# A change to a kernel

A Trainium2 kernel in raw Bass. Each change is traced through the code before it is run; then its result is given, and at the end why.

## The inputs

From the reference program:

~~~python
D_MODEL = 1024
BATCH = 1
SEQ = 256
DEPTH = 1
SSM_HEADS = 16
SSM_HEAD_DIM = 64
SSM_WIDTH = SSM_HEADS * SSM_HEAD_DIM
SSM_GROUPS = 2
SSM_STATE = 128
CONV_WIDTH = 4
CHUNK = 128
CONV_DIM = SSM_WIDTH + 2 * SSM_GROUPS * SSM_STATE
ATT_HEADS = 16
ATT_HEAD_DIM = 64
ATT_WIDTH = ATT_HEADS * ATT_HEAD_DIM
Q_BLOCK = 128
MIX_WIDTH = SSM_WIDTH + ATT_WIDTH
D_FF = 4 * D_MODEL
SPLITS = [SSM_WIDTH,
          SSM_WIDTH + CONV_DIM,
          SSM_WIDTH + CONV_DIM + SSM_HEADS,
          SSM_WIDTH + CONV_DIM + SSM_HEADS + ATT_WIDTH,
          SSM_WIDTH + CONV_DIM + SSM_HEADS + 2 * ATT_WIDTH,
          SSM_WIDTH + CONV_DIM + SSM_HEADS + 3 * ATT_WIDTH]
IN_COLS = SPLITS[-1] + ATT_HEADS
DEEPNORM_ALPHA = (2.0 * DEPTH) ** 0.25
DEEPNORM_BETA = (8.0 * DEPTH) ** -0.25
LN_EPS = 1e-5
RMS_EPS = 1e-5
DEPTH_2 = 2
N_MIXERS = 4
N_MEM = 256
EPS = 1e-6
NEG = -1e30
D_FF_2 = ((8 * D_MODEL // 3 + 255) // 256) * 256
POOL_WINDOWS = (2, 4, 8, 16)
NSA_HEADS = 16
def setup_inputs(seed=0):
    out = dict(first_inputs(seed))
    for name, value in second_inputs(seed + 1).items():
        if name != "x":
            out[name + "_2"] = value
    return out
def setup_inputs(seed=0):
    import zlib
    import numpy as np
    out = dict(_drawn_inputs(seed))
    spreads = {}
    factors = {'b_ada': 3.237,
     'conv_b': 8.0,
     'ssm_norm_w': 3.103,
     'attn_norm_w': 3.121,
     'ln1_b': 5.349,
     'ln2_b': 5.633,
     'ffn1_norm_2': 5.324,
     'mix_norm_2': 3.997,
     'xattn_norm_2': 8.0,
     'mem_norm_2': 8.0,
     'ffn2_norm_2': 6.377,
     'pool_b_2': 3.204,
     'nsa_cmp_pos_2': 2.68,
     'final_norm_2': 2.804}
    for name, (base, spread) in spreads.items():
        noise = np.random.default_rng([zlib.crc32(name.encode()), seed]).standard_normal(out[name].shape)
        drawn = base * np.exp(spread * noise) if base else spread * noise
        out[name] = __import__('jax').numpy.asarray(drawn.astype(out[name].dtype))
    for name, factor in factors.items():
        out[name] = (out[name] * factor).astype(out[name].dtype)
    return out
~~~

## The kernel

This version passes the check below. Parts that the changes do not touch are left out, as marked.

~~~python
from contextlib import ExitStack
import concourse.bass as bass
from concourse import mybir
F32 = mybir.dt.float32
F32R = mybir.dt.float32r
ACT = mybir.ActivationFunctionType
ALU = mybir.AluOpType
AX = mybir.AxisListType
P = 128
S = 256
D = 1024
KC = D // P
# ... lines 13 to 29 left out
_WIDTHS = [("b_ada", 48), ("conv_w", 48), ("conv_b", 12), ("ssm_w", 8), ("attn_w", 8),
           ("ln1_g", 8), ("ln1_b", 8), ("ln2_g", 8), ("ln2_b", 8), ("ffn1", 16), ("mix", 16),
           ("xattn", 16), ("mem", 16), ("ffn2", 16), ("pool_b", 8), ("pool_s", 8), ("final", 8),
# ... lines 33 to 49 left out
_FAMILIES = {
    "att": ([("fox", 32), ("xa0", 8), ("ns", 32), ("nw", 32), ("xa1", 8)],
            {k: None for k in ("qk", "l", "p", "tp", "pt", "pv")} | {"o": 4}),
    "res": ([("wout", 1), ("ln1", 1), ("ffout", 1), ("ln2", 1), ("f1out0", 1), ("pool", 1), ("xo0", 1),
             ("f2out0", 1), ("f1out1", 1), ("no", 1), ("xo1", 1), ("f2out1", 1)],
            {"hi": 8, "lo": 8, "sq": 8, "acc": 8, "mean": 1, "root": 1}),
    "ffn": ([("ffin", 16), ("f1in0", 22), ("f2in0", 22), ("f1in1", 22), ("f2in1", 22)],
            {k: None for k in ("sg", "h", "hi", "lo")}),
    "mix": ([("ssmt", 1), ("foxt", 1), ("xa0t", 1), ("nsat", 1), ("xa1t", 1)],
            {"y": 1, "tr": 4, "tev": 4, "hi": 8, "lo": 8}),
}
_ODD = {("wout", "hi"): 0, ("wout", "lo"): 0, ("wout", "sq"): 0,
        ("ln1", "sq"): 0, ("ln1", "acc"): 0, ("ln1", "mean"): 0, ("ln1", "root"): 0,
        ("ffout", "hi"): 0, ("ffout", "lo"): 0, ("ffout", "sq"): 0, ("ffin", "sg"): 0,
        ("f1out0", "hi"): 0, ("f1out0", "lo"): 0, ("f2out1", "hi"): 0, ("f2out1", "lo"): 0,
# ... lines 65 to 74 left out
        self.name, self.slots, self.size, self.n0, self.j0 = name, slots, size, n0, j0
# ... lines 76 to 85 left out
def build(nc, w, xT_d, memT_d, par_d, rows_d, cond_d, out_d):
# ... lines 87 to 90 left out
    with ctx:
        def sb(name, shape, dt=F32, stack=ctx):
            return stack.enter_context(nc.sbuf_tensor(name, shape, dt))
        def sem(name):
            return ctx.enter_context(nc.semaphore(name))
# ... lines 96 to 102 left out
        memN = sb("memN", [P, KC, S])
        par = sb("par", [P, NPAR])
        rows = sb("rows", [P, 64])
# ... lines 106 to 117 left out
        R = sb("R", [P, S])
# ... lines 119 to 132 left out
        tok = {n: sb("tok_" + n, [P, 2, 32]) for n in ("v", "mag", "e", "den", "y", "y2", "poly", "sp")}
# ... lines 134 to 156 left out
        cond = place("cond", [P, D], F32, 8)
# ... lines 158 to 161 left out
        T8 = place("T8", [P, KC, S], F32, 64)
# ... lines 163 to 170 left out
        mh = place("mh", [P, KC, S], F32R, 48)
        ml = place("ml", [P, KC, S], F32R, 56)
# ... lines 173 to 180 left out
        kT = place("kT", [P, KC, S], F32, 24)
        V = place("V", [P, 2, D], F32, 48)
        ks = place("ks", [P, 2, G_KV, S], F32, 24)
        kw = place("kw", [P, 2, G_KV, S], F32, 32)
        kz = [place(f"kz{b}", [P, KC, S], F32, (24, 56)[b]) for b in range(2)]
        vs = place("vs", [P, 2, 256], F32, 48)
        vw = place("vw", [P, 2, 256], F32, 50)
        Z = place("Z", [P, G_KV, S], F32, 52)
        bk = place("bk", [P, CMP_J, G_KV, NCMP], F32, 56)
        bk_hi = [place(f"bk_hi{b}", [P, CMP_J, 60], F32R, 60 + 8 * b) for b in range(2)]
        bk_lo = [place(f"bk_lo{b}", [P, CMP_J, 60], F32R, 64 + 8 * b) for b in range(2)]
        Xk = place("Xk", [P, KC, S], F32, 40)
        Xv = place("Xv", [P, 2, D], F32, 8)
        LC = place("LC", [P, 2, H * NCMP], F32, 52)
        HX = place("HX", [P, 2, HB], F32, 54)
        VB = place("VB", [P, 512], F32, 56)
        GH = [place(f"GH{b}", [GB, 256], F32, 58 + b) for b in range(2)]
        wa = place("wa", [P, KC, S], F32, 16)
        wb = place("wb", [P, KC, S], F32, 24)
        arena = sb("arena", [P, 80 * 256])
        def pb(name):
            return ctx.enter_context(nc.psum_tensor(name, [P, 512], F32))
        G = [pb(f"G{b}") for b in range(2)]
        L = [pb(f"L{b}") for b in range(2)]
        T = [pb(f"T{b}") for b in range(2)]
        O = [pb(f"O{b}") for b in range(2)]
        sems = {}
        def q(name):
            key = SHARED[name][0] if name in SHARED else name.replace(".", "_")
            if key not in sems:
                sems[key] = sem(key)
            return sems[key]
        def nth(name, count):
            return (SHARED[name][1] if name in SHARED else 0) + count
        s_load = [sem(f"s_load{b}") for b in range(RING)]
        s_hi = sem("s_hi")
        s_lo = sem("s_lo")
        s_mm = sem("s_mm")
        s_ev = [sem(f"s_ev{b}") for b in range(2)]
        s_in = sem("s_in")
        s_par = sem("s_par")
        s_spill = sem("s_spill")
        s_back = sem("s_back")
        s_out = sem("s_out")
        def mod_buffer(k):
            if k < MOD_FIRST:
                return mod_w[k % 4], (k % 4, 16 * (k // 4 + 1))
            k -= MOD_FIRST
            return mod_w2[k % 2], (4 + k % 2, 16 * (k // 2 + 1))
        beside_slots = {"fox": [("wouta", 0), ("wouta", 1), ("wouta", 2)],
                        "ns": [("xk1", 2), ("xk1", 3), ("xv1", 0)], "nw": [("xv1", 1), ("xv1", 2)]}
        def mem_out(name, slot):
            return Xk[:, 2 * slot:2 * slot + 2, :] if name == "xk1" else Xv[:, :, slot * 256:(slot + 1) * 256]
        def window_sums(own, eng, c0, c1, turns):
            src = T8
            for g, dst in enumerate(turns):
                w_, c = 1 << g, slice(max(c0, 2 * g), c1)
                own(eng.tensor_copy(dst[:, c, 0:w_], src[:, c, 0:w_]))
                own(eng.tensor_tensor(dst[:, c, w_:S], src[:, c, w_:S], src[:, c, 0:S - w_], ALU.add))
                src = dst
        def window_means(own, eng, g):
            dst, c = (wa, wb)[g % 2], slice(2 * g, 2 * g + 2)
            own(eng.tensor_tensor(dst[:, c, 0:16], dst[:, c, 0:16], bc(icnt[:, g, :].unsqueeze(1), [P, 2, 16]), ALU.mult))
            own(eng.tensor_scalar(dst[:, c, 16:S], dst[:, c, 16:S], 1.0 / (2 << g), None, ALU.mult))
            own(eng.tensor_tensor(dst[:, c, :], dst[:, c, :], T8[:, c, :], ALU.subtract))
        def xbc_slot(slot):
            return (slot + 4) % 6
        def pc(name, k=0):
            return par[:, COL[name] + k:COL[name] + k + 1]
        def bc(ap, shape):
            return ap.broadcast_to(shape)
        class Chain:
            def __init__(self, eng, name):
                self.eng, self.sem, self.n = eng, q(name), 0
            def __call__(self, ins):
                self.n += 1
                ins.then_inc(self.sem, 1)
                self.eng.wait_ge(self.sem, self.n)
        def taken(eng, j, i=0, groups=4):
            eng.wait_ge(s_ev[j % 2], j // 2 + 1 + i * (groups // 2))
        def all_taken(eng, j):
            for back in (1, 2):
                taken(eng, j - back)
        def tiles2(bank):
            return bank[:, :].rearrange("p (f c) -> p f c", f=2)
        def h8(ap):
            return ap.rearrange("p (h d) -> p h d", h=8)
        block = ctx.enter_context(nc.Block())
        @block.sync
# ... lines 270 to 277 stand in the diff
                    sp.wait_ge(s_mm, n - RING + 1 + i * RING)
                sp.dma_start(raw[n % RING][:, 0:s.size], w[s.name][slot + i * RING]).then_inc(s_load[n % RING], 16)
            for s in st.values():
                turns = s.slots // RING
                if s.name == "dtf":
                    all_taken(sp, st["xv0"].j0)
                    sp.dma_start(mem_kv[0], kT[:]).then_inc(s_spill, 16)
                if s.name == "xo0":
                    sp.wait_ge(s_mm, st["f1out0"].n0 + 16)
                    sp.wait_ge(s_spill, 32)
                    sp.dma_start(Xk[:], mem_kv[0]).then_inc(s_back, 16)
                    sp.dma_start(Xv[:], mem_kv[1]).then_inc(s_back, 16)
                if turns >= 2:
                    with sp.Fori(0, turns) as i:
                        for slot in range(RING):
# ... lines 293 to 298 stand in the diff
                        all_taken(sp, st["dtf"].j0)
                        sp.dma_start(mem_kv[1], V0[:]).then_inc(s_spill, 16)
            for ft in range(KC):
                sp.wait_ge(q("final"), ft + 1)
                sp.dma_start(out_d[:, ft, :], T8[:, ft, :]).then_inc(s_out, 16)
            sp.wait_ge(s_out, 16 * KC)
        @block.tensor
        def _(pe):
            mm = nc.tensor.matmul
            def mm3(out, l_hi, l_lo, r_hi, r_lo, start, stop):
                mm(out, l_hi, r_hi, start=start, stop=False)
                mm(out, l_hi, r_lo, start=False, stop=False)
                return mm(out, l_lo, r_hi, start=False, stop=stop)
            def slot_begins(s, slot, j, i, groups):
                pe.wait_ge(s_lo, s.n0 + slot + 1 + i * RING)
                if j is not None and j >= 2:
                    pe.wait_ge(s_ev[j % 2], j // 2 + i * (groups // 2))
            def gemm_a(s, slot, j, x_h, x_l, kn=KC, nf=2, k0=0, start=True, stop=True, cols=S,
                       ready=None, i=0, groups=4):
                n = s.n0 + slot
                slot_begins(s, slot, j if start else None, i, groups)
                wh = w_hi[n % RING][:, 0:kn * nf * P].rearrange("p (k f c) -> p k f c", k=kn, f=nf)
                wl = w_lo[n % RING][:, 0:kn * nf * P].rearrange("p (k f c) -> p k f c", k=kn, f=nf)
                for f in range(nf):
                    for k in range(kn):
                        if ready and f == 0:
                            pe.wait_ge(q(ready), nth(ready, k + 1))
                        last = mm3(G[j % 2][:, f * S:f * S + cols], wh[:, k, f, :], wl[:, k, f, :],
                                   x_h[:, k0 + k, 0:cols], x_l[:, k0 + k, 0:cols],
                                   start and k == 0, stop and k == kn - 1)
                last.then_inc(s_mm, 1)
            def gemm_b(s, slot, j, x_h, x_l, width=256, ready=None, k0=0):
                n = s.n0 + slot
                slot_begins(s, slot, j, 0, 4)
                wh = w_hi[n % RING][:, 0:KC * width].rearrange("p (k c) -> p k c", k=KC)
                wl = w_lo[n % RING][:, 0:KC * width].rearrange("p (k c) -> p k c", k=KC)
                for t in range(2):
                    for k in range(KC):
# ... lines 337 to 374 left out
            def mean8(name, bank, ready=None):
                for k in range(KC):
                    if ready:
                        pe.wait_ge(q(ready), k + 1)
                    last = mm(bank[:, 0:S], ones_d[:], T8[:, k, :], start=k == 0, stop=k == KC - 1)
# ... lines 380 to 429 left out
            pe.wait_ge(q("mem.acc"), 1)
            mm(L[1][:, 0:S], ones_d[:], T8[:, 0, :], start=True, stop=True).then_inc(q("mem.var"), 1)
            for slot in range(4):
                gemm_a(st["xk0"], slot, st["xk0"].j0 + slot, mh, ml, ready="mem0.lo" if slot == 0 else None)
            for slot in range(4):
                gemm_b(st["xv0"], slot, st["xv0"].j0 + slot, mh, ml)
            gemm_b(st["dtf"], 0, st["dtf"].j0, x_hi, x_lo, width=32, ready="h0.lo")
# ... lines 437 to 518 left out
            attention("fox", H, HD, lambda t: P * (t + 1), qk_fox, lambda h, c: V[:, c, h * HD:(h + 1) * HD],
                      lambda step: share("fox", step, hid_hi, hid_lo, ready="ssmt.lo"))
# ... lines 521 to 523 left out
            for slot in range(4):
                gemm_a(s, slot, s.j0 + slot, hid_hi, hid_lo, k0=8, ready="foxt.lo" if slot == 0 else None)
# ... lines 526 to 552 left out
            ffn_in(st["ffin"], "ln1.lo")
            ffn_out(st["ffout"], "ffin.lo", HID1, 2)
            mean("ffout", L[0])
            mean8("ffout", L[1], "ffout.sq8")
            def ffn(l, f, before):
                ffn_in(st[f"f{f}in{l}"], before + ".lo", lambda: mean(before, L[0]))
                ffn_out(st[f"f{f}out{l}"], f"f{f}in{l}.lo", HID2, 1)
            def xattn(l, before):
                name = f"xa{l}"
                j = {x: st[f"x{x}{l}"].j0 for x in "qo"}
                for slot in range(4):
                    gemm_a(st[f"xq{l}"], slot, j["q"] + slot, x_hi, x_lo,
                           ready=before + ".lo" if slot == 0 else None)
# ... lines 566 to 577 left out
                for slot in range(4):
                    gemm_a(st[f"xo{l}"], slot, j["o"] + slot, hid_hi, hid_lo,
                           ready=name + "t.lo" if slot == 0 else None)
# ... lines 581 to 584 left out
            for g in range(4):
                j = s.j0 + g
                pe.wait_ge(s_ev[j % 2], j // 2)
                pe.wait_ge(q("pmix.lo"), g + 1)
# ... lines 589 to 598 left out
            for slot in range(4):
                gemm_a(st["nq"], slot, st["nq"].j0 + slot, x_hi, x_lo,
                       ready="f1out1.lo" if slot == 0 else None)
# ... lines 602 to 619 left out
            gemm_a(st["xk1"], 0, st["xk1"].j0, x_hi, x_lo, ready="mem1.lo")
# ... lines 621 to 673 left out
            for slot in range(4):
                gemm_a(st["no"], slot, st["no"].j0 + slot, hid_hi, hid_lo,
                       ready="nsat.lo" if slot == 0 else None)
# ... lines 677 to 680 left out
        def _(act):
# ... lines 682 to 688 left out
            def splits_to(k):
                while at[0] <= min(k, len(split_order) - 1):
                    split(*split_order[at[0]])
                    at[0] += 1
# ... lines 693 to 708 left out
            def features_hi(name, chunk0, gain=None):
                for b in range(4):
                    act.wait_ge(q(name + ".tr"), nth(name + ".tr", b + 1))
                    for f in range(2):
                        ft = 2 * b + f
                        act_(hid_hi[:, chunk0 + ft, :], T[b % 2][:, f * S:(f + 1) * S], ACT.Copy,
                             scale=pc(gain, ft) if gain else 1.0).then_inc(q(name + ".hi"), 1)
# ... lines 716 to 746 left out
            def hi_and_squares(name, ft, gain, squares=True):
                if gain:
                    act_(x_hi[:, ft, :], X[:, ft, :], ACT.Copy, scale=pc(*gain(ft))).then_inc(q(name + ".hi"), 1)
                if squares:
                    act_(T8[:, ft, :], X[:, ft, :], ACT.Square).then_inc(q(name + ".sq"), 1)
            def residual(name, s, gain, nf, per):
                for g in range(KC // nf):
                    if s.name != "pool":
                        splits_to(s.n0 + g * per + per - 1 + AHEAD)
                    taken(act, s.j0 + g)
                    for f in range(nf):
                        hi_and_squares(name, g * nf + f, gain)
            def ffn_in(s, before, width, chunks):
                def slot_(slot, i=0):
                    j = s.j0 + slot
                    if chunks == 2:
                        result(s, slot, i)
                        act_(sg[slot % 2][:, :], G[j % 2][:, :], ACT.Relu).then_inc(s_ev[j % 2], 1)
                    else:
                        taken(act, j, i)
                        act_(sg[slot % 2][:, 0:S], gu[slot % 2][:, 0, :], ACT.Silu).then_inc(q(s.name + ".sg"), 1)
                    act.wait_ge(q(s.name + ".h"), nth(s.name + ".h", slot + 1 + i * RING))
                    c0 = chunks * slot + i * (chunks * RING)
                    act_(hid_hi[:, bass.ds(c0, chunks), :], hb[slot % 2][:, 0:width].rearrange("p (k c) -> p k c", k=chunks),
                         ACT.Copy).then_inc(q(s.name + ".hi"), 1)
                for slot in range(4):
                    splits_to(s.n0 + slot + AHEAD)
                    if slot == 0 and before:
                        root(before, L[0][:, 0:S], eps2)
                    slot_(slot)
                turns = (s.slots - AHEAD) // RING - 1
                with act.Fori(0, turns) as i:
                    for slot in range(4, 8):
                        split(s, slot + AHEAD, i)
                        slot_(slot, i)
                at[0] += turns * RING
                for slot in range(4 + 4 * turns, s.slots):
                    splits_to(s.n0 + slot + AHEAD)
                    slot_(slot)
# ... lines 786 to 798 stand in the diff
                act_(x_hi[:, ft, :], T8[:, ft, :], ACT.Copy).then_inc(q("h0.hi"), 1)
            copies(st["xv0"], lambda k: V0[:, :, k * 256:(k + 1) * 256])
            s = st["xbc"]
            def conv_silu(ft, count):
                act.wait_ge(q("ssm.cv"), count)
                act_(XB[:, ft, :], XB[:, ft, :], ACT.Silu).then_inc(q("ssm.conv"), 1)
            def exps():
                act.wait_ge(q("ssm.v"), 1)
                own(act_(tok["mag"][:], tok["v"][:], ACT.Abs))
                act_(tok["e"][:], tok["mag"][:], ACT.Exp, scale=-1.0).then_inc(q("ssm.exp"), 1)
                act_(negA[:], rows[:, 32:48], ACT.Exp).then_inc(q("ssm.exp"), 1)
            def z_silu(slot):
                z = st["z"]
                splits_to(z.n0 + slot + AHEAD)
                result(z, slot)
                if slot == 0:
                    act.wait_ge(s_spill, 32)
                act_(Zs[:, :, slot * 256:(slot + 1) * 256], tiles2(G[(z.j0 + slot) % 2]), ACT.Silu)\
                    .then_inc(s_ev[(z.j0 + slot) % 2], 1)
            splits_to(st["dtf"].n0 + AHEAD)
            act.wait_ge(q("ssm.pad"), 1)
            for slot in range(s.slots):
                splits_to(s.n0 + slot + AHEAD)
                result(s, slot)
                f0 = 2 * xbc_slot(slot)
                act_(CX[:, f0:f0 + 2, 3:3 + S], tiles2(G[(s.j0 + slot) % 2]), ACT.Copy)\
                    .then_inc(s_ev[(s.j0 + slot) % 2], 1)
                if slot:
                    f0 = 2 * xbc_slot(slot - 1)
                    conv_silu(f0, 2 * slot - 1)
                    conv_silu(f0 + 1, 2 * slot)
                if slot == 1:
                    exps()
            conv_silu(6, 11)
            conv_silu(7, 12)
            act.wait_ge(q("ssm.bt"), 1)
            act_(BT[:], L[0][:, 0:S].rearrange("p (g c) -> p g c", g=2), ACT.Copy).then_inc(q("ssm.bts"), 1)
            z_silu(0)
            for b in range(4):
                t, fh = divmod(b, 2)
                act.wait_ge(q("ssm.xtr"), b + 1)
                if b == 0:
                    act.wait_ge(s_spill, 16)
                act_(XsT[:, t, fh * 512:(fh + 1) * 512], T[b % 2][:, :], ACT.Copy).then_inc(q("ssm.xt"), 1)
                if b == 1:
                    z_silu(1)
            z_silu(2)
            z_silu(3)
# ... lines 847 to 879 left out
            row_squares("foxt", AO, T8[:, 0:4, :].rearrange("p a b -> p (a b)"))
            features_hi("foxt", 8, "attn_w")
            def layer_norm(name, s, after, nf, per):
# ... lines 883 to 887 left out
                for ft in range(KC):
                    act.wait_ge(q(name + ".cent"), ft + 1)
                    act_(T8[:, ft, :], X[:, ft, :], ACT.Square).then_inc(q(name + ".sq8"), 1)
# ... lines 891 to 894 left out
            def after1(ft):
                if ft == 0:
                    act.wait_ge(q("ln1.mod"), 1)
                act_(T8[:, ft, :], X[:, ft, :], ACT.Identity, bias=ln_mod[:, 1, ft:ft + 1], scale=ln_mod[:, 0, ft:ft + 1])\
                    .then_inc(q("ln1.t"), 1)
                act.wait_ge(q("ln1.t"), ft + 1)
                act_(x_hi[:, ft, :], T8[:, ft, :], ACT.Copy).then_inc(q("ln1.hi"), 1)
            def after2(ft):
                if ft % 2 == 0:
                    own(act_(X[:, ft, :], X[:, ft, :], ACT.Identity, bias=pc("ln2_b", ft), scale=pc("ln2_g", ft)))
# ... lines 905 to 926 left out
            for g in range(4):
                act.wait_ge(q(f"pmix.p{g}"), 1)
                src = (wa, wb)[g % 2]
                act_(x_hi[:, 2 * g:2 * g + 2, :], src[:, 2 * g:2 * g + 2, :], ACT.Copy).then_inc(q("pmix.hi"), 1)
# ... lines 931 to 974 left out
            for ft in range(KC):
                act_(x_hi[:, ft, :], memN[:, ft, :], ACT.Copy, scale=pc("mem", 8 + ft)).then_inc(q("mem1.hi"), 1)
# ... lines 977 to 1021 left out
        def _(dve):
# ... lines 1023 to 1025 left out
            def modulation_half(k, f):
# ... lines 1027 to 1030 left out
                last = v.tensor_tensor_reduce(out=part, in0=part, in1=cond[:], scale=1.0, scalar=0.0, op0=ALU.mult,
# ... lines 1032 to 1053 left out
            def split(s, slot, i=0):
                b = (s.n0 + slot) % RING
                dve.wait_ge(s_hi, s.n0 + slot + 1 + i * RING)
                v.tensor_tensor(w_lo[b][:, 0:s.size], raw[b][:, 0:s.size], w_hi[b][:, 0:s.size].bitcast(F32),
                                ALU.subtract).then_inc(s_lo, 1)
            def splits_to(k):
                while at[0] <= min(k, len(split_order) - 1):
                    split(*split_order[at[0]])
                    at[0] += 1
# ... lines 1063 to 1067 left out
            def inverse(name):
                dve.wait_ge(q(name + ".root"), nth(name + ".root", 1))
                own(v.reciprocal(R[:], Rs[:]))
# ... lines 1071 to 1076 left out
            def features_lo(name, chunk0, gain=None):
                for b in range(4):
                    dve.wait_ge(q(name + ".hi"), nth(name + ".hi", 2 * b + 2))
                    for f in range(2):
                        ft = 2 * b + f
                        v.scalar_tensor_tensor(hid_lo[:, chunk0 + ft, :], T[b % 2][:, f * S:(f + 1) * S],
                                               pc(gain, ft) if gain else 1.0, hid_hi[:, chunk0 + ft, :].bitcast(F32),
                                               ALU.mult, ALU.subtract).then_inc(q(name + ".lo"), 1)
                    dve.wait_ge(q(name + ".lo"), nth(name + ".lo", 2 * b + 2))
                    dve.nop().then_inc(q(name + ".tev"), 1)
            def beside(attention_name, step):
                turn, part = divmod(step, SHARE)
                slots = beside_slots[attention_name]
                if turn < len(slots) and part >= 4:
# ... lines 1091 to 1096 left out
                    last = v.tensor_tensor(w_lo[n % RING][:, c], raw[n % RING][:, c], w_hi[n % RING][:, c].bitcast(F32),
                                           ALU.subtract)
# ... lines 1099 to 1143 left out
            def residual(name, s, nf, per, factor, gain):
                def lo(ft):
                    dve.wait_ge(q(name + ".hi"), nth(name + ".hi", ft + 1))
                    v.scalar_tensor_tensor(x_lo[:, ft, :], X[:, ft, :], pc(*gain(ft)), x_hi[:, ft, :].bitcast(F32),
                                           ALU.mult, ALU.subtract).then_inc(q(name + ".lo"), 1)
                for g in range(KC // nf):
# ... lines 1150 to 1164 left out
                    if gain and g:
                        for f in range(nf):
                            lo((g - 1) * nf + f)
                if gain:
                    for f in range(nf):
                        lo(KC - nf + f)
            def ffn_in(s, before, width, chunks):
                def lo(slot, i=0):
                    dve.wait_ge(q(s.name + ".hi"), nth(s.name + ".hi", slot + 1 + i * RING))
                    c0 = chunks * slot + i * (chunks * RING)
                    v.tensor_tensor(hid_lo[:, bass.ds(c0, chunks), :],
                                    hb[slot % 2][:, 0:width].rearrange("p (k c) -> p k c", k=chunks),
                                    hid_hi[:, bass.ds(c0, chunks), :].bitcast(F32), ALU.subtract)\
                        .then_inc(q(s.name + ".lo"), 1)
                def slot_(slot, split_ahead, i=0):
                    j = s.j0 + slot
                    if chunks == 1:
                        result(s, slot, i)
                        v.tensor_tensor(gu[slot % 2][:], tiles2(G[j % 2]), bc(R[:].unsqueeze(1), [P, 2, S]), ALU.mult)\
                            .then_inc(s_ev[j % 2], 1)
                        split_ahead()
                    if slot:
                        lo(slot - 1, i)
                    if chunks == 1:
                        dve.wait_ge(q(s.name + ".sg"), nth(s.name + ".sg", slot + 1 + i * RING))
                        taken(dve, j, i)
                        other = gu[slot % 2][:, 1, :]
                    else:
                        taken(dve, j, i)
                        other = sg[slot % 2][:, 0:width]
                    v.tensor_tensor(hb[slot % 2][:, 0:width], sg[slot % 2][:, 0:width], other, ALU.mult)\
                        .then_inc(q(s.name + ".h"), 1)
                    if chunks == 2:
                        split_ahead()
                for slot in range(4):
                    if slot == 0 and before:
                        inverse(before)
                    slot_(slot, lambda: splits_to(s.n0 + slot + AHEAD))
                turns = (s.slots - AHEAD) // RING - 1
                with dve.Fori(0, turns) as i:
                    for slot in range(4, 8):
                        slot_(slot, lambda: split(s, slot + AHEAD, i), i)
                at[0] += turns * RING
                for slot in range(4 + 4 * turns, s.slots):
                    slot_(slot, lambda: splits_to(s.n0 + slot + AHEAD))
                lo(s.slots - 1)
            dve.wait_ge(q("consts"), 1)
            own(v.reciprocal(icnt[:], icnt[:]))
            dve.wait_ge(q("mem.sq"), 1)
# ... lines 1214 to 1230 stand in the diff
            own(v.tensor_tensor(memN[:], memN[:], bc(R[:].unsqueeze(1), [P, KC, S]), ALU.mult))
            own(v.tensor_tensor(pool_bs[:], par[:, COL["pool_b"]:COL["pool_b"] + 8],
                                par[:, COL["pool_s"]:COL["pool_s"] + 8], ALU.mult))
            for slot in range(4):
                modulations_to(2 * slot + 2)
                splits_to(slot + AHEAD)
            biased(0, 16)
            dve.wait_ge(s_in, 16)
            for ft in range(KC + 1):
                if ft < KC:
                    v.tensor_scalar(T8[:, ft, :], X[:, ft, :], mod1[:, 8 + ft:9 + ft], mod[:, ft:ft + 1],
                                    ALU.mult, ALU.add).then_inc(q("h0.t"), 1)
                if ft:
                    dve.wait_ge(q("h0.hi"), ft)
                    v.tensor_tensor(x_lo[:, ft - 1, :], T8[:, ft - 1, :], x_hi[:, ft - 1, :].bitcast(F32),
                                    ALU.subtract).then_inc(q("h0.lo"), 1)
            splits_over(st["xv0"])
            s = st["dtf"]
            splits_to(s.n0 + AHEAD)
            result(s, 0)
            t32 = lambda c0: bc(rows[:, c0:c0 + 32].unsqueeze(1), [P, 2, 32])
            v.tensor_tensor(tok["v"][:], G[s.j0 % 2][:, 0:64].rearrange("p (t c) -> p t c", t=2), t32(0), ALU.add)\
                .then_inc(s_ev[s.j0 % 2], 1)
            taken(dve, s.j0)
            v.tensor_scalar(tok["v"][:, :, 16:32], tok["v"][:, :, 16:32], -1.0, None, ALU.mult).then_inc(q("ssm.v"), 1)
            def steps_and_gates():
                dve.wait_ge(q("ssm.exp"), 2)
                own(v.tensor_scalar(tok["den"][:], tok["e"][:], 2.0, None, ALU.add))
                own(v.reciprocal(tok["y"][:], tok["den"][:]))
                own(v.tensor_tensor(tok["y"][:], tok["y"][:], tok["e"][:], ALU.mult))
                own(v.tensor_tensor(tok["y2"][:], tok["y"][:], tok["y"][:], ALU.mult))
                own(v.tensor_scalar(tok["poly"][:], tok["y2"][:], 2.0 / 17, 2.0 / 15, ALU.mult, ALU.add))
                for k in (13, 11, 9, 7, 5, 3, 1):
                    own(v.tensor_tensor(tok["poly"][:], tok["poly"][:], tok["y2"][:], ALU.mult))
                    own(v.tensor_scalar(tok["poly"][:], tok["poly"][:], 2.0 / k, None, ALU.add))
                own(v.tensor_tensor(tok["poly"][:], tok["poly"][:], tok["y"][:], ALU.mult))
                own(v.scalar_tensor_tensor(tok["sp"][:], tok["v"][:], 0.0, tok["poly"][:], ALU.max, ALU.add))
                own(v.tensor_copy(dt_t[:], tok["sp"][:, :, 0:16]))
                own(v.tensor_scalar(lf[:], tok["sp"][:, :, 16:32], -1.0, None, ALU.mult))
                own(v.tensor_scalar(negA[:], negA[:], -1.0, None, ALU.mult))
                v.tensor_tensor(a_t[:], dt_t[:], bc(negA[:].unsqueeze(1), [P, 2, H]), ALU.mult).then_inc(q("ssm.a"), 1)
            s = st["xbc"]
            for slot in range(s.slots):
                splits_to(s.n0 + slot + AHEAD)
                taken(dve, s.j0 + slot)
                for ft in (2 * xbc_slot(slot), 2 * xbc_slot(slot) + 1):
                    own(v.tensor_scalar(XB[:, ft, :], CX[:, ft, 3:3 + S], pc("conv_w", 36 + ft), pc("conv_b", ft),
                                        ALU.mult, ALU.add))
                    for k in (2, 1, 0):
                        last = v.scalar_tensor_tensor(XB[:, ft, :], CX[:, ft, k:k + S], pc("conv_w", 12 * k + ft),
                                                      XB[:, ft, :], ALU.mult, ALU.add)
                        if k:
                            own(last)
                    last.then_inc(q("ssm.cv"), 1)
                if slot == 1:
                    steps_and_gates()
            heads8 = lambda ap: bc(ap.unsqueeze(2), [P, 8, HD])
            dve.wait_ge(q("ssm.cb"), 1)
            v.tensor_tensor(CB[:], O[0][:, :].rearrange("p (k c) -> p k c", k=4), bc(U[:].unsqueeze(1), [P, 4, P]),
                            ALU.mult).then_inc(q("ssm.cbm"), 1)
            for b in range(4):
                t, fh = divmod(b, 2)
# ... lines 1293 to 1300 left out
            for u in range(9):
# ... lines 1302 to 1305 left out
                if u and u % 2 == 0:
# ... lines 1307 to 1312 left out
                    if c == 1:
                        dve.wait_ge(q("ssm.off"), g + 1)
                        tmp = T8[:, 0:2, :].rearrange("p a b -> p (a b)")
# ... lines 1316 to 1346 left out
            def layer_norm(name, s, gate0, nf, per):
# ... lines 1348 to 1353 left out
                for ft in range(KC):
                    v.tensor_tensor(X[:, ft, :], X[:, ft, :], L[0][:, 0:S], ALU.subtract).then_inc(q(name + ".cent"), 1)
                dve.wait_ge(q(name + ".cent"), KC)
                inverse(name)
            def normalised(name, ft):
                v.tensor_tensor(X[:, ft, :], X[:, ft, :], R[:], ALU.mult).then_inc(q(name + ".xn"), 1)
# ... lines 1360 to 1366 left out
            for ft in range(KC):
                dve.wait_ge(q("ln1.hi"), nth("ln1.hi", ft + 1))
                v.tensor_tensor(x_lo[:, ft, :], T8[:, ft, :], x_hi[:, ft, :].bitcast(F32), ALU.subtract)\
                    .then_inc(q("ln1.lo"), 1)
            for ft in range(KC):
                last = v.tensor_scalar(X[:, ft, :], X[:, ft, :], pc("ln1_g", ft), pc("ln1_b", ft), ALU.mult, ALU.add)
# ... lines 1373 to 1378 left out
            for ft in range(0, KC, 2):
                dve.wait_ge(q("ffout.xn"), ft + 2)
                v.tensor_scalar(X[:, ft + 1, :], X[:, ft + 1, :], pc("ln2_g", ft + 1), pc("ln2_b", ft + 1),
                                ALU.mult, ALU.add).then_inc(q("ln2.odd"), 1)
            for ft in range(KC):
                dve.wait_ge(q("ln2.hi"), nth("ln2.hi", ft + 1))
                v.scalar_tensor_tensor(x_lo[:, ft, :], X[:, ft, :], pc("ffn1", ft), x_hi[:, ft, :].bitcast(F32),
                                       ALU.mult, ALU.subtract).then_inc(q("ln2.lo"), 1)
            def scaled_queries(s, scale, before):
                for slot in range(4):
# ... lines 1389 to 1393 left out
                    v.scalar_tensor_tensor(qT[:, 2 * slot:2 * slot + 2, :], tiles2(G[j % 2]), scale,
                                           bc(R[:].unsqueeze(1), [P, 2, S]), ALU.mult, ALU.mult).then_inc(s_ev[j % 2], 1)
# ... lines 1396 to 1407 left out
            for ft in range(KC):
                v.scalar_tensor_tensor(T8[:, ft, :], X[:, ft, :], pc("mix", ft), R[:], ALU.mult, ALU.mult)\
# ... lines 1410 to 1416 left out
            for g, src in enumerate((wa, wb, wa, wb)):
                c = slice(2 * g, 2 * g + 2)
                dve.wait_ge(q("pmix.hi"), g + 1)
                v.tensor_tensor(x_lo[:, c, :], src[:, c, :], x_hi[:, c, :].bitcast(F32), ALU.subtract)\
                    .then_inc(q("pmix.lo"), 1)
            dve.wait_ge(q("pmix.x"), KC)
            residual("pool", st["pool"], 2, 0, lambda ft: pc("pool_s", ft), lambda ft: ("xattn", ft))
# ... lines 1424 to 1431 left out
            def scaled_keys(s, turn):
# ... lines 1433 to 1435 left out
                v.tensor_tensor(gu[turn % 2][:], tiles2(G[s.j0 % 2]), bc(R[:].unsqueeze(1), [P, 2, S]), ALU.mult)\
                    .then_inc(s_ev[s.j0 % 2], 1)
            for b, name in enumerate(("nkc", "nvc")):
# ... lines 1439 to 1450 left out
                v.tensor_tensor(bk_lo[b][:], bk[:].rearrange("p j g n -> p j (g n)"), bk_hi[b][:].bitcast(F32),
                                ALU.subtract).then_inc(q("nsa.bk"), 1)
# ... lines 1453 to 1457 left out
            for ft in range(KC):
                dve.wait_ge(q("mem1.hi"), ft + 1)
                v.scalar_tensor_tensor(x_lo[:, ft, :], memN[:, ft, :], pc("mem", 8 + ft), x_hi[:, ft, :].bitcast(F32),
                                       ALU.mult, ALU.subtract).then_inc(q("mem1.lo"), 1)
# ... lines 1462 to 1480 left out
            for t in range(2):
# ... lines 1482 to 1485 left out
                v.tensor_tensor(heads(LC[:, t, :]), heads(LC[:, t, :]), each(wc[:, t, :]), ALU.subtract)\
# ... lines 1487 to 1515 left out
            for ft in range(KC):
                v.scalar_tensor_tensor(T8[:, ft, :], X[:, ft, :], pc("final", ft), R[:], ALU.mult, ALU.mult)\
                    .then_inc(q("final"), 1)
        @block.gpsimd
        def _(pool):
# ... lines 1521 to 1534 left out
            def load_modulation(k):
                w_, load = mod_buffer(k)
                if MOD_FIRST > k >= 4:
                    pool.wait_ge(q("ada"), k - 3)
                if k >= MOD_FIRST + 2:
                    pool.wait_ge(q("ada"), k - 1)
                g_.dma_start(w_[:], w["ada"][k]).then_inc(q(f"ada_load{load[0]}"), 16)
            for t_, x_ in ((ones_d, 1.0 / D), (ones, 1.0), (zero, 0.0), (eps1, EPS1), (eps2, EPS2), (ident, 0.0),
                           (U, 1.0), (SG, 1.0), (mask, 0.0), (vis, 1.0), (own_rows, 1.0), (cmask, 0.0), (KD, 0.0)):
                last = g_.memset(t_[:], x_)
            own(last)
            select(ident[:], [[-1, P]], 1, ALU.not_equal, 1.0)
            select(U[:], [[1, P]], -1, ALU.is_ge, 0.0)
            select(SG[:, P:2 * P], [[-1, P]], 1, ALU.is_gt, 0.0)
            select(mask[:, P:2 * P], [[-1, P]], 1, ALU.is_ge, NEG)
            select(vis[:], [[0, 1]], 1, ALU.is_ge, 0.0, base=-31)
            for t in range(2):
                select(cmask[:, t, :], [[-16, NCMP]], 1, ALU.is_ge, NEG, base=P * t - 31)
            select(own_rows[:], [[-NCMP, 8]], 1, ALU.is_ge, 0.0)
            select(own_rows[:], [[NCMP, 8]], -1, ALU.is_ge, 0.0, base=NCMP - 1)
            own(g_.iota(icnt[:, 3, :], [[1, 16]], base=1, channel_multiplier=0, allow_small_or_imprecise_dtypes=True))
            for g in range(4):
                last = g_.tensor_scalar(icnt[:, g, :], icnt[:, 3, :], float(2 << g), None, ALU.min)
            own(last)
            g_.nop().then_inc(q("consts"), 1)
            for k in range(MOD_FIRST):
                pool.wait_ge(s_load[min(k, 2) + 1], 16)
                load_modulation(k)
            pool.wait_ge(q("ada"), MOD_FIRST)
            own(g_.memset(CX[:, :, 0:3], 0.0))
            g_.nop().then_inc(q("ssm.pad"), 1)
            pool.wait_ge(q("ssm.a"), 1)
            for u in range(8):
                c, g, hq = u // 4, u // 2 % 2, u % 2
                if u >= 2:
                    pool.wait_ge(q("ssm.seg"), u - 1)
                g_.tensor_tensor(AS[u % 2][:], bc(SG[:, P:2 * P].unsqueeze(1), [P, 4, P]),
                                 bc(a_t[:, c, 8 * g + 4 * hq:8 * g + 4 * hq + 4].unsqueeze(2), [P, 4, P]), ALU.mult)\
                    .then_inc(q("ssm.as"), 1)
                if u == 1:
                    pool.wait_ge(q("ssm.xt"), 4)
                    for t in range(2):
                        last = g_.tensor_tensor(Y[:, t, :].rearrange("p (h d) -> p h d", h=H),
                                                XsT[:, t, :].rearrange("p (h d) -> p h d", h=H),
                                                bc(rows[:, 48:64].unsqueeze(2), [P, H, HD]), ALU.mult)
                    last.then_inc(q("ssm.dx"), 1)
            def scaled_masks(h):
                g_.tensor_scalar(RB[h % 2][:, 0:P], SG[:, P:2 * P], lf[:, 0, h:h + 1], None, ALU.mult)
                g_.tensor_scalar(RB[h % 2][:, P:3 * P], SG[:, :], lf[:, 1, h:h + 1], None, ALU.mult)\
                    .then_inc(q("fox.rb"), 1)
            pool.wait_ge(q("ssmt.in"), 1)
            for k in range(MOD_FIRST, 20):
                if k == MOD_FIRST + 2:
                    zeros("fox", kz[0], kz[1])
                if k == 18:
                    scaled_masks(0)
                    scaled_masks(1)
                load_modulation(k)
            for h in range(2, H):
                if h in (4, 6, 8, 11):
                    load_modulation({4: 20, 6: 21, 8: 22, 11: 23}[h])
                pool.wait_ge(q("fox.qk"), nth("fox.qk", 2 * h - 2))
                scaled_masks(h)
            def sums(name, src, event, count=lambda k: k + 1):
                for ft in range(KC):
                    event(ft)
                    if ft == 0:
                        ins = g_.tensor_copy(acc[:], src[:, 0, :])
                    else:
                        pool.wait_ge(q(name + ".acc"), nth(name + ".acc", ft))
                        ins = g_.tensor_tensor(acc[:], acc[:], src[:, ft, :], ALU.add)
                    ins.then_inc(q(name + ".acc"), 1)
            def squares(name):
                sums(name, T8, lambda ft: pool.wait_ge(q(name + ".sq"), nth(name + ".sq", ft + 1)))
            sums("wout", X, lambda ft: taken(pool, st["woutb"].j0 + ft // 2))
            sums("ffout", X, lambda ft: taken(pool, st["ffout"].j0 + ft))
            squares("ln2")
            squares("f1out0")
            pool.wait_ge(q("f1out0.acc"), nth("f1out0.acc", KC))
            pool.wait_ge(q("pmix.h"), 4)
            window_sums(own, g_, 0, 4, (wa, wb))
            for g in range(2):
# ... lines 1617 to 1660 left out
def lay_out(x):
# ... lines 1662 to 1694 left out
    parts = {"b_ada": _cols(g("b_ada")),
# ... lines 1696 to 1699 left out
             "xattn": _cols(g("xattn_norm_2")), "mem": _cols(g("mem_norm_2")), "ffn2": _cols(g("ffn2_norm_2")),
# ... lines 1701 to 1705 left out
    rows = np.concatenate([g("dt_bias")[0], g("f_bias")[0], g("a_log")[0], g("d_skip")[0]])
    rows = np.ascontiguousarray(np.broadcast_to(rows, (P, 64)))
    cond = np.ascontiguousarray(np.broadcast_to(g("c"), (P, D)))
    return out, _features(g("x")[0]), _features(g("mem_2")[0]), par, rows, cond
def kernel(**inputs):
# ... lines 1711 to 1713 left out
    streams, x, mem, par, rows, cond = lay_out(inputs)
# ... lines 1715 to 1720 left out
    args = [given(n, a) for n, a in (("xT", x), ("memT", mem), ("par_in", par), ("rows_in", rows),
                                 ("cond_in", cond))]
# ... lines 1723 to 1726 left out
~~~

## The check

Each version is built for the chip and then run in the instruction-level simulator with its race detector on. The run must end, and the outputs must be finite and agree with the reference within bounds. A version can fail by a data race, a semaphore race, a deadlock, NaN or inf, wrong values, a read of memory that it has not written, or a refusal by the build. The simulator fills memory that was never written with NaN and refuses most reads of bytes that still belong to an earlier tile. The race detector takes semaphore waits and drains, with what follows from them, as order. Queue order serves between TensorE's matmuls and transposes, except in the row-tile case below; on another engine it does not order a compute instruction's write after an earlier compute instruction's read, whatever the distance. It also counts as data races, when nothing orders them, two engines on one PSUM bank and 32-partition quadrant, reads included; two matmuls from different row tiles of one tiling mode into one bank and quadrant; and two Pool instructions in which different Q7 cores both read or both write the same 16 partitions, the cores being counted from each operand's start partition. A wait on an engine's compute instruction covers its earlier compute instructions. Most reads of SBUF or PSUM bytes last written under another tensor's name are refused, padding included.

## Change 1, to the kernel above

~~~diff
--- before.py
+++ after.py
@@ -270,8 +270,6 @@
         def _(sp):
             sp.dma_start(memN[:], memT_d).then_inc(q("mem_in"), 16)
             sp.dma_start(par[:], par_d).then_inc(s_par, 16)
-            sp.dma_start(rows[:], rows_d).then_inc(s_par, 16)
-            sp.dma_start(cond[:], cond_d).then_inc(q("cond_in"), 16)
             def load(s, slot, i=0):
                 n = s.n0 + slot
                 if n >= RING:
@@ -293,6 +291,9 @@
                             load(s, slot, i)
                 for slot in range(turns * RING if turns >= 2 else 0, s.slots):
                     load(s, slot)
+                    if s.n0 + slot == 1:
+                        sp.dma_start(rows[:], rows_d).then_inc(s_par, 16)
+                        sp.dma_start(cond[:], cond_d).then_inc(q("cond_in"), 16)
                     if s.n0 + slot == 3:
                         sp.dma_start(X[:], xT_d).then_inc(s_in, 16)
                     if s.name == "xbc" and slot == 4:
@@ -786,13 +787,14 @@
             act.wait_ge(q("mem_in"), 16)
             act_(T8[:], memN[:], ACT.Square).then_inc(q("mem.sq"), 1)
             act.wait_ge(q("consts"), 1)
-            act.wait_ge(s_par, 32)
             root("mem", L[1][:, 0:S], eps2, ".var")
-            act.wait_ge(q("cond_in"), 16)
-            act_(cond[:], cond[:], ACT.Silu).then_inc(q("cact"), 1)
+            splits_to(0)
             for ft in range(KC):
                 act.wait_ge(q("mem0.t"), ft + 1)
                 act_(mh[:, ft, :], T8[:, ft, :], ACT.Copy).then_inc(q("mem0.hi"), 1)
+            splits_to(1)
+            act.wait_ge(q("cond_in"), 16)
+            act_(cond[:], cond[:], ACT.Silu).then_inc(q("cact"), 1)
             copies(st["xk0"], lambda k: kT[:, 2 * k:2 * k + 2, :])
             for ft in range(KC):
                 act.wait_ge(q("h0.t"), ft + 1)
@@ -1214,17 +1216,17 @@
             for half in (4, 2):
                 own(v.tensor_tensor(T8[:, 0:half, :], T8[:, 0:half, :], T8[:, half:2 * half, :], ALU.add))
             v.tensor_tensor(T8[:, 0, :], T8[:, 0, :], T8[:, 1, :], ALU.add).then_inc(q("mem.acc"), 1)
-            dve.wait_ge(s_par, 32)
+            dve.wait_ge(s_par, 16)
             dve.wait_ge(q("mem.root"), 1)
             own(v.reciprocal(R[:], Rs[:]))
-            for ft in range(KC + 1):
-                if ft < KC:
-                    v.scalar_tensor_tensor(T8[:, ft, :], memN[:, ft, :], pc("mem", ft), R[:], ALU.mult, ALU.mult)\
-                        .then_inc(q("mem0.t"), 1)
-                if ft:
-                    dve.wait_ge(q("mem0.hi"), ft)
-                    v.tensor_tensor(ml[:, ft - 1, :], T8[:, ft - 1, :], mh[:, ft - 1, :].bitcast(F32),
-                                    ALU.subtract).then_inc(q("mem0.lo"), 1)
+            for ft in range(KC):
+                v.scalar_tensor_tensor(T8[:, ft, :], memN[:, ft, :], pc("mem", ft), R[:], ALU.mult, ALU.mult)\
+                    .then_inc(q("mem0.t"), 1)
+            splits_to(0)
+            for ft in range(KC):
+                dve.wait_ge(q("mem0.hi"), ft + 1)
+                v.tensor_tensor(ml[:, ft, :], T8[:, ft, :], mh[:, ft, :].bitcast(F32), ALU.subtract)\
+                    .then_inc(q("mem0.lo"), 1)
             splits_to(1)
             dve.wait_ge(q("cact"), 1)
             dve.wait_ge(q("mem0.t"), KC)
~~~

### Trace

1. The hunks in order.
- Sync, head: the DMAs `rows` (`s_par`, +16) and `cond` (`cond_in`, +16) leave the top of the queue.
- Sync, load loop: the same two DMAs return after the load with `s.n0 + slot == 1`.
- Scalar: `act.wait_ge(s_par, 32)` goes; `splits_to(0)` and `splits_to(1)` are placed around the `mem0.hi` copies; the `cond` Silu moves behind them. Touches `raw`, `w_hi`, `s_hi`, `mh`, T8, `cond`, `cact`.
- Vector: `wait_ge(s_par, 32)` becomes 16; the interleaved loop becomes eight `mem0.t` writes, `splits_to(0)`, then eight `mem0.lo` subtractions into `ml`.

2. Sync order after the change: memN (`mem_in`), par (`s_par` +16), load 0 (`s_load[0]`), load 1 (`s_load[1]`), rows (`s_par` +16), cond (`cond_in` +16), load 2, load 3, X (`s_in`). `load` waits only under `if n >= RING`. The value of RING is in left-out lines, but the gpsimd wait `s_load[min(k, 2) + 1]` indexes up to 3, so RING is at least 4 and loads 0 and 1 wait on nothing. The rows DMA is therefore issued with no wait after the par DMA; both may be in flight together.

3. Are the moved DMAs sure to be issued? The condition sits in the non-Fori loop. The first stream is `xk0`, whose four slots are run with `for slot in range(4)`, and s_load[1..3] are used at once. If `turns` is 1 for it, `range(0, s.slots)` runs slot 1 and the condition holds once. The existing line for `s.n0 + slot == 3` issues X from the same loop, and `s_in` is waited for by the Vector engine, so slots 1 and 3 of that stream both pass here. Closed.

4. Can the new splits deadlock? Scalar: `mem.sq`, root, `splits_to(0)`, which splits weight 0 after its load and raises `s_hi` to 1 (body left out, but the Vector half waits `s_hi >= n0 + slot + 1`). Then the copies wait `mem0.t` 1..8. Vector: root, reciprocal, `mem0.t` 1..8 with no wait inside, then split 0 waiting `s_hi >= 1`, then `mem0.hi` 1..8. Scalar's split 0 depends on the load alone and comes before the copies; Vector's writes of T8 depend on no copy. Next, Vector's `splits_to(1)` needs `s_hi >= 2`, given by Scalar's `splits_to(1)` after copy 8, which needs `mem0.t >= 8`, already given. No cycle.

5. Does the deferred Silu of `cond` starve anything? Scalar waits `cond_in >= 16`; Sync issues cond without waiting on Scalar. Vector waits `cact >= 1` only after its own `splits_to(1)`. Gpsimd's modulation loads wait on `s_load[1]` to `s_load[3]` and `ada`. `cond_in` has a single DMA shown, so 16 names that DMA alone. Closed by `act.wait_ge(q("cond_in"), 16)` before the Silu.

6. Data of the split loop. Vector writes T8[:, 0..7] and raises `mem0.t`; Scalar copy ft waits `ft + 1` and writes `mh[:, ft]`; Vector's subtraction ft waits `mem0.hi >= ft + 1`. First trip: hi >= 1, ml[0]. Middle, ft = 4: hi >= 5. Last, ft = 7: hi >= 8. T8 is read back by Vector after its own writes, which Scalar's copy has waited for, so the chain `mem0.t` then `mem0.hi` orders it. `ml` totals eight `mem0.lo`, as the matmul's `ready="mem0.lo"` uses. T8 from the halving adds: the mean matmul over T8[:, 0] finishes before `mem.var`, and then root, and Vector waits `mem.root`, before the write. Closed.

7. Who now orders `par`? The first reader is `pc("mem", ft)` on Vector, behind `dve.wait_ge(s_par, 16)`. Par adds 16 and rows adds 16 on the same `s_par`. Before the change the wait was 32, which needs every increment of both. With 16, which increments meet it? Nothing makes the rows DMA wait until Vector has passed this wait (step 2). The Trainium skill's DMA page says that a DMA runs on up to 16 engines finishing independently, each posting +1, and that with two DMAs in flight on one semaphore a wait can pass before the first has landed, because the second's early completions fill the count. It also says completion is not FIFO per issuing engine. So 16 may be, say, 12 from par and 4 from rows, or all from rows. Does Vector's earlier path establish par? `mem.sq` rests on `mem_in`, `consts` on gpsimd, `mem.root` on these; none waits on par. Nor does that path wait for load 1. The wait can be met by different increments: a semaphore race.

8. Is a shared DMA count with a low wait used elsewhere safely? `s_spill` has 16 and 32 waits. On Scalar, `z_silu(0)` waits 32 before the loop whose `b == 0` waits 16, so that lower wait decides nothing. It does not excuse step 7, where 16 is the only threshold.

9. Who orders `rows`? Readers: Vector's `t32(0)` at dtf, Scalar's `negA` from `rows[:, 32:48]`, gpsimd's `rows[:, 48:64]`. Previously both `s_par >= 32` waits covered them. After the change no printed wait reaches 32. `cond_in >= 16` and `s_in >= 16` belong to later DMAs on the same issuing queue. Helper bodies such as `biased` are left out; on the printed lines no wait on `s_par` that needs the rows DMA comes before the read of rows.

10. Other par readers on Scalar, now without their own wait on `s_par`, add nothing new.

11. Ranking. The ambiguous `s_par >= 16` wait is met at the very start of the Vector stream and exists on every schedule, since rows is issued unconditionally with no ordering after that wait. The read of rows comes later, at the dtf tile. No cycle, bounds fault or illegal operand was found. The forecast is that the version fails first by a semaphore race on `s_par`.

Verdict before the run: it fails with a semaphore race (chance of passing: 8 in 100).

### Result

The version failed with a semaphore race.

~~~text
SemaphoreRace: DVE (I-12334) waits for semaphore $110 s_par >= 16, which can be met by SP (I-53) (incremented it to 16) and also by SP (I-56) (incremented it to 32): on hardware the wait may pass after either.
~~~

## Trying a fix

Step 7 found this: DVE's `s_par >= 16` can be met by SP I-53 (par, likely) or I-56 (rows, likely). `rows` must leave `s_par`. Counting it on `cond_in`, waited to 32 before `cact`, also gives step 9's readers a wait that needs rows.

~~~diff
--- before.py
+++ after.py
@@ -293,5 +293,5 @@
                     load(s, slot)
                     if s.n0 + slot == 1:
-                        sp.dma_start(rows[:], rows_d).then_inc(s_par, 16)
+                        sp.dma_start(rows[:], rows_d).then_inc(q("cond_in"), 16)
                         sp.dma_start(cond[:], cond_d).then_inc(q("cond_in"), 16)
                     if s.n0 + slot == 3:
@@ -794,5 +794,5 @@
                 act_(mh[:, ft, :], T8[:, ft, :], ACT.Copy).then_inc(q("mem0.hi"), 1)
             splits_to(1)
-            act.wait_ge(q("cond_in"), 16)
+            act.wait_ge(q("cond_in"), 32)
             act_(cond[:], cond[:], ACT.Silu).then_inc(q("cact"), 1)
             copies(st["xk0"], lambda k: kT[:, 2 * k:2 * k + 2, :])
~~~

Par alone now raises `s_par`, so 16 is its whole count. The rows and cond DMAs together give `cond_in` 32, which Scalar awaits before the Silu. Vector reads `rows` after `cact`, Pool after `ssm.a`, and Scalar after its own wait. The risk is a left-out wait on `s_par` at 32 or on `cond_in` at 16, or a left-out read of `rows` before `cact`; none is printed, so a pass is likely. Chance of passing: 88 in 100.

The patched version passed the check.

The run bears out the cause on `s_par`. The patch cures the fault: par alone is printed raising it, and a wait for both increments covers rows and cond. Unlike in change 1, the `cond` Silu now also waits for rows, as it did before the change through Scalar's `s_par` wait of 32. The message gives only instruction numbers; the pairing of I-53 with par and I-56 with rows follows from the issue order, in which par is the first printed DMA on `s_par` and rows the second. The patched version was not run on a chip.

## Why change 1 failed

A later increment is safe for a count wait if it is ordered after the wait, or after the increments that the wait counted; rows had neither order. The old threshold, 32, equalled 16 + 16 and needed every increment of both DMAs, which protected par and rows alike. A chip could be harmed: `pc("mem", ft)` could read par before it has landed.

The trace in hindsight. The forecast was right. Step 7 decided it: par and rows each add 16 to `s_par`, and nothing holds rows back until the wait of 16 has passed.

Step 11 says the wait is met "at the very start of the Vector stream". False: before it stand the `consts` wait, the `icnt` reciprocal, the `mem.sq` wait and three halving adds.

On step 9's reads of rows the failing run shows nothing. The patched version orders those reads through the `cond_in` wait of 32, so its pass does not test them without it.

Step 4 rests on Scalar's left-out `split` body; step 2 does not need the unseen value of `RING`, since the printed index into `s_load` bounds it from below. The message, with its second increment, bears out step 3: the rows DMA is issued.

To carry over. When a change touches a wait for a count, or what raises its semaphore, list every increment of that semaphore. The wait says which increments have arrived if each one that it leaves out is ordered after the wait, or after the increments that it counts.
